# Single-pass output product and eviction, a shorter PE loop with the last product after it, eighteen Q buffers in pairs, and K/V loads through dma_start

A Trainium2 kernel in Tile, reviewed for correctness before it was run.

## The reference

~~~python
import numpy as np
def setup_inputs():
    batch, heads, seq, dim = (8, 12, 1024, 64)
    return {'Q': np.random.randn(batch, heads, seq, dim).astype(np.float32), 'K': np.random.randn(batch, heads, seq, dim).astype(np.float32), 'V': np.random.randn(batch, heads, seq, dim).astype(np.float32), 'stride': 64}
def reference(Q: np.ndarray, K: np.ndarray, V: np.ndarray, stride: int) -> np.ndarray:
    batch, heads, seq, dim = Q.shape
    scale = 1.0 / np.sqrt(dim)
    result = np.zeros_like(V)
    for i in range(seq):
        attend_positions = np.arange(0, seq, stride)
        q = Q[:, :, i:i + 1, :].copy()
        k = K[:, :, attend_positions, :].copy()
        v = V[:, :, attend_positions, :].copy()
        scores = np.einsum('bhqd,bhkd->bhqk', q, k) * scale
        weights = np.exp(scores - np.max(scores, axis=-1, keepdims=True))
        weights = weights / (np.sum(weights, axis=-1, keepdims=True) + 1e-10)
        result[:, :, i, :] = np.einsum('bhqk,bhkd->bhqd', weights, v)[:, :, 0, :]
    return result.astype(np.float32)
import numpy as _np_drawn
_drawn = setup_inputs
def setup_inputs():
    _np_drawn.random.seed(228257001)
    return _drawn()
~~~

## The kernel before

This version passed the check below.

~~~python
import dataclasses
import math
from contextlib import ExitStack
import concourse.bass as bass
import concourse.tile as tile
from concourse import bass_utils, mybir
from concourse._compat import with_exitstack
FP32 = mybir.dt.float32
BF16 = mybir.dt.bfloat16
I16 = mybir.dt.int16
I32 = mybir.dt.int32
AF = mybir.ActivationFunctionType
ALU = mybir.AluOpType
def _ap_with(ap: bass.AP, new_ap, extra_offset: int = 0) -> bass.AP:
    return dataclasses.replace(
        ap, ap=[list(p) for p in new_ap], offset=ap.offset + extra_offset
    )
def _copy(nc, out: bass.AP, in_: bass.AP):
    sides = [
        mybir.BassSymbolicTensorAccessPattern(
            ap=side.ap, dtype=side.dtype, bass_ap=side,
            is_dma=True, for_custom_bir_dma=True,
        )
        for side in (in_, out)
    ]
    return nc.sync.add_instruction(
        mybir.InstDMACopy(
            name=nc.get_next_instruction_name(), engine=mybir.EngineType.SP,
            ins=sides[:1], outs=sides[1:], queue="qSPDynamicHW",
            mode="Copy",
        )
    )
class Program:
    ENGINES = ("PE", "DVE", "ACT", "POOL", "SP")
    def __init__(self, nc, tc):
        self.nc, self.tc, self.ops = nc, tc, []
        self.writer, self.readers = {}, {}
    def op(self, engine, fn, reads=(), writes=(), after=(), lane=None, gate=None, gates=(), times=1, looped=False, last=False):
        i = len(self.ops)
        deps, own = set(after), set()
        for k in reads:
            deps.add(self.writer.get(k))
            own.add(self.writer.get(k))
        for k in writes:
            deps.update(self.readers.get(k, ()))
            deps.add(self.writer.get(k))
            own.add(self.writer.get(k))
        deps.discard(None)
        for k in reads:
            self.readers.setdefault(k, []).append(i)
        for k in writes:
            self.writer[k], self.readers[k] = i, []
        self.ops.append(dict(
            engine=engine, fn=fn, lane=lane or engine, deps=deps, own=own,
            gate=gate, gates=gates, times=times, last=last, looped=looped,
        ))
        return i
    def plan(self):
        known = {e: {} for e in self.ENGINES}
        before = {e: {} for e in self.ENGINES}
        signals = set()
        carriers = {}
        for i, o in enumerate(self.ops):
            if o["gate"]:
                carriers.setdefault(o["gate"], []).extend([i] * o["times"])
        def learn(e, d):
            for k, v in self.ops[d]["done"].items():
                known[e][k] = max(known[e].get(k, -1), v)
        for i, o in enumerate(self.ops):
            e, waits, gate_waits = o["engine"], [], list(o["gates"])
            for gate, n in o["gates"]:
                assert carriers[gate][n - 1] < i, (i, gate, n)
                learn(e, carriers[gate][n - 1])
            for d in sorted(o["deps"], reverse=True):
                p = self.ops[d]
                if p["lane"] == e and (e == "PE" or d not in o["own"]):
                    continue
                if known[e].get(p["lane"], -1) >= d:
                    continue
                assert not o["looped"], ("needs more gates", i, e, d, p["lane"])
                while d is not None and self.ops[d]["gate"]:
                    later = (j for j in range(d + 1, i) if self.ops[j]["lane"] == p["lane"])
                    d = next(later, None)
                if d is None:
                    raise AssertionError(("nothing behind the gate", i, e, p["gate"]))
                else:
                    waits.append(d)
                learn(e, d)
            o["waits"], o["gates"] = waits, gate_waits
            signals.update(waits)
            done = dict(known[e])
            if o["lane"] == e:
                for k, v in before[e].items():
                    done[k] = max(done.get(k, -1), v)
                before[e] = done
            done[o["lane"]] = i
            o["done"] = done
        counts = {}
        for i, o in enumerate(self.ops):
            transfer = o["lane"] != o["engine"]
            o["step"] = 16 if transfer else int(i in signals or o["engine"] == "PE" or o["last"])
            if o["gate"]:
                assert not transfer and i not in signals, (i, o)
                o["step"] = 0
            assert o["step"] or o["gate"] or not o["looped"], (i, o)
            if o["step"]:
                counts[o["lane"]] = counts.get(o["lane"], 0) + o["step"]
            o["count"] = counts.get(o["lane"], 0)
        return counts, list(carriers)
    def emit(self, loop):
        nc = self.nc
        engines = {
            "PE": nc.tensor, "DVE": nc.vector, "ACT": nc.scalar,
            "POOL": nc.gpsimd, "SP": nc.sync,
        }
        counts, names = self.plan()
        sems = {lane: nc.alloc_semaphore(f"at_{lane}") for lane in counts}
        gates = {name: nc.alloc_semaphore(f"gate_{name}") for name in names}
        with self.tc.tile_critical(no_gpsimd_drain=True):
            for e in ("ACT", "DVE", "POOL"):
                engines[e].addr_align(128, max_nops=0)
            begun = False
            for o in self.ops:
                if o["looped"]:
                    if not begun:
                        loop(sems, gates)
                        begun = True
                    continue
                for gate, n in o["gates"]:
                    assert o["engine"] == "PE" and not begun
                    engines[o["engine"]].wait_ge(gates[gate], n)
                for d in o["waits"]:
                    p = self.ops[d]
                    engines[o["engine"]].wait_ge(sems[p["lane"]], p["count"])
                r = o["fn"]()
                if o["gate"]:
                    r.then_inc(gates[o["gate"]], o["times"])
                elif o["step"]:
                    r.then_inc(sems[o["lane"]], o["step"])
            nc.sync.wait_ge(sems["ACT"], counts["ACT"])
        stores = [(sems[lane], n) for lane, n in counts.items() if lane.startswith("out")]
        return stores, [*sems.values(), *gates.values()]
@with_exitstack
def kernel_body(
    ctx: ExitStack,
    tc: tile.TileContext,
    Q: bass.AP,
    K: bass.AP,
    V: bass.AP,
    stride: int,
    out: bass.AP,
):
    nc = tc.nc
    B, H, S, D = Q.shape
    NK = S // stride
    scale = 1.0 / math.sqrt(D)
    P = 128
    HG = 4
    NG = B * H // HG
    NC = NG // 2
    SD = S * D
    TURN = 2
    assert B * H == NG * HG and S == 1024 and D == 64 and NK == 16 and NG % TURN == 0
    BUFS = 16
    RUN = 4
    assert NG % RUN == 0 and BUFS % RUN == 0
    sb = ctx.enter_context(tc.tile_pool(name="sb", bufs=1))
    ps = ctx.enter_context(tc.tile_pool(name="ps", bufs=1, space=bass.MemoryType.PSUM))
    edge = sb.tile([P, 32], FP32, name="edge")
    quads = [sb.tile([P, RUN, 32 * D], FP32, name=f"quad{i}") for i in range(BUFS // RUN)]
    qn = [quads[i // RUN][:, i % RUN] for i in range(BUFS)]
    k_raw = sb.tile([P, NC, D], FP32, name="k_raw")
    k_bf, k_r = [sb.tile([P, NC, D], BF16, name=f"k_half{i}") for i in range(2)]
    v_raw = sb.tile([P, NC, D], FP32, name="v_raw")
    qb = [sb.tile([P, 32 * D], BF16, name=f"qb{i}") for i in range(2)]
    qt = [sb.tile([P, 32 * D], BF16, name=f"qt{i}") for i in range(2)]
    identity = sb.tile([P, P], BF16, name="identity")
    sel = sb.tile([P, 2], FP32, name="sel")
    k_t = sb.tile([P, NG + 4, 2, 4 * NK], BF16, name="k_t")
    v_all = sb.tile([P, NG + 4, 4, D], BF16, name="v_all")
    top = [sb.tile([P, 32], FP32, name=f"top{i}") for i in range(2)]
    low = sb.tile([P, 32, NK], FP32, name="low")
    ex = [sb.tile([P, 32, NK], FP32, name=f"ex{i}") for i in range(2)]
    total = [sb.tile([P, 32], FP32, name=f"total{i}") for i in range(2)]
    rec = [sb.tile([P, 32], FP32, name=f"rec{i}") for i in range(2)]
    wt_all = sb.tile([P, 2, 32, NK], BF16, name="wt_all")
    wt = [wt_all[:, i] for i in range(2)]
    wb_all = sb.tile([P, 2, 8, P], BF16, name="wb_all")
    wb = [wb_all[:, i] for i in range(2)]
    sc_ps = [ps.tile([P, 512], FP32, name=f"sc{i}") for i in range(2)]
    tp_ps = [ps.tile([P, 8, D], BF16, name=f"tp{i}") for i in range(2)]
    o_ps = ps.tile([P, 4, 512], FP32, name="o")
    prog = Program(nc, tc)
    op = prog.op
    def load(g):
        n = 32
        op("SP", lambda: _copy(
            nc, qn[g % BUFS],
            _ap_with(Q, [[HG * SD // n, n], [1, HG * SD // n]], g * HG * SD),
        ), writes=[f"qn{g % BUFS}{h}" for h in range(2)], lane=f"q{g % BUFS}")
    kv_src = [[stride * D, P], [2 * HG * SD, NC], [1, D]]
    def load_rows(name, tile_, src, lane):
        op("SP", lambda: _copy(
            nc, tile_, _ap_with(src, kv_src),
        ), writes=[name], lane=lane)
    load_rows("k_raw", k_raw, K, "k")
    load(0)
    load_rows("v_raw", v_raw, V, "v")
    for g in range(1, BUFS):
        load(g)
    op("POOL", lambda: nc.gpsimd.memset(identity, 0.0), writes=["identity"])
    op("POOL", lambda: nc.gpsimd.affine_select(
        out=identity, in_=identity, compare_op=ALU.not_equal, fill=1.0, base=0,
        pattern=[[-1, P]], channel_multiplier=1,
    ), reads=["identity"], writes=["identity"])
    op("DVE", lambda: nc.vector.memset(k_t, 0.0),
       writes=[f"k_t{c}{s}" for c in range(2) for s in range(4)])
    op("DVE", lambda: nc.vector.memset(wt_all, 0.0), writes=["wt0", "wt1"])
    op("DVE", lambda: nc.vector.memset(wb_all, 0.0),
       writes=[f"wb{i}{a}" for i in range(2) for a in range(2)])
    op("DVE", lambda: nc.vector.tensor_reduce(
        out=sel, in_=identity.rearrange("p (q h k) -> p h q k", h=2, k=NK),
        op=ALU.max, axis=mybir.AxisListType.XY,
    ), reads=["identity"], writes=["sel"])
    op("POOL", lambda: nc.gpsimd.memset(v_all.rearrange("p g s d -> p (g s d)").bitcast(FP32), 0.0),
       writes=[f"v{c}{a}{b}{m}" for c in range(2) for a in range(2) for b in range(2) for m in range(2)] + ["none"])
    def key_rows():
        op("ACT", lambda: nc.scalar.copy(k_bf, k_raw), reads=["k_raw"], writes=["k_bf"])
        op("DVE", lambda: nc.vector.transpose(
            k_r.rearrange("p n d -> p (n d)").bitcast(I32),
            k_bf.rearrange("p n d -> p (n d)").bitcast(I32),
        ), reads=["k_bf"], writes=["k_r"])
    def keys(c, h, engine):
        src, dst = 32 * (2 * c + h // 2), 32 * h
        col = NK * h
        fn = {"DVE": nc.vector.tensor_copy, "ACT": nc.scalar.copy}[engine]
        op(engine, lambda: fn(
            k_t[dst : dst + 32, c : NG : 2, :, col : col + NK],
            k_r[src : src + 32].rearrange(
                "p n (a k f) -> p a n f k", a=2, f=2
            )[:, h % 2],
        ), reads=["k_r"], writes=[f"k_t{c}{h}"])
    parts = (slice(0, 2), slice(2, NC))
    apart = []
    def values(c, a, b, m, engine="POOL"):
        src, dst, part = 32 * (2 * c + b), 32 * (2 * a + b), parts[m]
        fn = {"POOL": nc.gpsimd.tensor_copy, "ACT": nc.scalar.copy}[engine]
        op(engine, lambda: fn(
            v_all[dst : dst + 32, 3 + c + 2 * part.start : 3 + c + 2 * part.stop - 1 : 2, 2 * a + b],
            v_raw[src : src + 32, part],
        ), reads=["v_raw"] + apart * (engine == "POOL"), writes=[f"v{c}{a}{b}{m}"])
        if engine == "POOL":
            apart[:] = [f"v{c}{a}{b}{m}"]
    half = 16 * D
    def cast(g, shared):
        q, b = qn[g % BUFS], qb[g % 2]
        if shared:
            op("ACT", lambda: nc.scalar.copy(b[:, half:], q[:, half:]),
               reads=[f"qn{g % BUFS}1"], writes=[f"qb{g % 2}1"])
            op("POOL", lambda: nc.gpsimd.tensor_copy(out=b[:, 0:half], in_=q[:, 0:half]),
               reads=[f"qn{g % BUFS}0"] + apart, writes=[f"qb{g % 2}0"])
            apart[:] = [f"qb{g % 2}0"]
        else:
            op("POOL", lambda: nc.gpsimd.tensor_copy(out=b, in_=q),
               reads=[f"qn{g % BUFS}{h}" for h in range(2)] + apart,
               writes=[f"qb{g % 2}{h}" for h in range(2)])
            apart[:] = [f"qb{g % 2}0"]
    def transpose(g):
        k_in = {0: "0", 1: "1"}.get(g)
        words = qt[g % 2].bitcast(I32)
        if g >= NG:
            op("DVE", lambda: nc.vector.memset(edge[:, g - NG : g - NG + 1], 0.0), gate="turned", times=1 if g == NG else 3)
            return
        op("DVE", lambda: nc.vector.transpose(
            _ap_with(words, [words.ap[0], [1, 2], [D, 16], [2, 32]]), qb[g % 2].bitcast(I32),
        ), reads=[f"qb{g % 2}0", f"qb{g % 2}1"] + [f"k_t{k_in}{h}" for h in range(4) if k_in],
           writes=[f"qt{g % 2}"], gate="turned")
    def score_products(g, k):
        for i in range(8):
            for f in range(2):
                r = nc.tensor.matmul(
                    sc_ps[g % 2][:, 64 * i : 64 * i + 64],
                    lhsT=_ap_with(qt[g % 2], [qt[g % 2].ap[0], [2, P]], extra_offset=2 * P * i + f),
                    rhs=k_t[:, k, f], start=f == 0, stop=f == 1,
                )
        return r
    def scores(g):
        op("PE", None, reads=[f"qt{g % 2}"] + [f"k_t{g % 2}{h}" for h in range(4)],
           writes=[f"sc{g % 2}"], gates=[("turned", g + 1)], looped=True)
    def largest(g):
        s = sc_ps[g % 2].rearrange("p (t k) -> p t k", k=NK)
        m = top[g % 2]
        op("DVE", lambda: nc.vector.tensor_reduce(
            out=m, in_=s, op=ALU.max, axis=mybir.AxisListType.X,
        ), reads=[f"sc{g % 2}"], writes=[f"top{g % 2}"])
        op("DVE", lambda: nc.vector.tensor_tensor(
            out=low, in0=s, in1=m.unsqueeze(2).to_broadcast([P, 32, NK]), op=ALU.subtract,
        ), reads=[f"sc{g % 2}", f"top{g % 2}"], writes=["low"])
    def raise_(g):
        op("ACT", lambda: nc.scalar.activation(
            out=ex[g % 2], in_=low, func=AF.Exp, bias=0.0, scale=scale,
        ), reads=["low"], writes=[f"ex{g % 2}"])
    def sums(g):
        op("DVE", lambda: nc.vector.tensor_reduce(
            out=total[g % 2], in_=ex[g % 2], op=ALU.add, axis=mybir.AxisListType.X,
        ), reads=[f"ex{g % 2}"], writes=[f"total{g % 2}"])
        op("DVE", lambda: nc.vector.reciprocal(rec[g % 2], total[g % 2]),
           reads=[f"total{g % 2}"], writes=[f"rec{g % 2}"])
    def weights(g):
        op("POOL", lambda: nc.gpsimd.tensor_tensor(
            out=wt[g % 2], in0=ex[g % 2],
            in1=rec[g % 2].unsqueeze(2).to_broadcast([P, 32, NK]), op=ALU.mult,
        ), reads=[f"ex{g % 2}", f"rec{g % 2}"] + [k for k in apart if k[0] == "v"], writes=[f"wt{g % 2}"], gate="weighted", times=1 if g < NG - 1 else 3)
    def turn_products(g):
        for c in range(4):
            r = nc.tensor.transpose(
                tp_ps[g % 2][:, 2 * c : 2 * c + 2].rearrange("p a b -> p (a b)"),
                wt[g % 2][:, 8 * c : 8 * c + 8].rearrange("p t k -> p (t k)"), identity,
            )
        return r
    def turn(g):
        op("PE", None, reads=[f"wt{g % 2}", "identity"], writes=[f"tp{g % 2}"],
           gates=[("weighted", g + 1)] if g >= 0 else [], looped=True)
    def spread(g):
        for a in range(2):
            op("ACT", lambda a=a: nc.scalar.activation(
                out=wb[g % 2][:, :, 64 * a : 64 * a + 64], in_=tp_ps[g % 2],
                func=AF.Copy, scale=sel[:, a : a + 1],
            ), reads=[f"tp{g % 2}", "sel"], writes=[f"wb{g % 2}{a}"])
    def output_products(g, k, n):
        for c in range(2 * n, 2 * n + 2):
            for u in range(2):
                r = nc.tensor.matmul(
                    _ap_with(
                        o_ps, [o_ps.ap[0], [128, 2], [256, 2], [1, D]],
                        extra_offset=512 * c + D * u,
                    ),
                    lhsT=wb[g % 2][:, 2 * c + u],
                    rhs=v_all[:, k].rearrange("p s d -> p (s d)"), start=True, stop=True,
                )
        return r
    def outputs(g, n):
        op("PE", None, reads=[f"wb{g % 2}0", f"wb{g % 2}1"] + [
               f"v{g % 2}{a}{b}{int(g >= 4)}" if 0 <= g < NG else "none" for a in range(2) for b in range(2)
           ], writes=[f"o{n}"], gates=[(f"free{n}", g + 1)] if g >= 0 else [], looped=True)
    def evict(g, n):
        to = qn[g % BUFS].rearrange("p (b c x d) -> p c b (x d)", b=2, c=4, d=D)
        half = slice(2 * n, 2 * n + 2)
        plain = g >= NG - 1 - 2 * n
        ready = [f"wb{(g + 1) % 2}0", f"wb{(g + 1) % 2}1"] * (n == 0)
        op("ACT", lambda: nc.scalar.copy(
            to[:, half], o_ps[:, half].rearrange("p c (b x) -> p c b x", b=2)
        ), reads=[f"o{n}"] + ready, writes=[f"qn{g % BUFS}{n}"],
           gate=None if plain else f"free{n}", last=g == NG - 1 and n == 1)
        if plain:
            free([f"qn{g % BUFS}{n}"], n)
    def free(reads, n):
        op("ACT", lambda: nc.scalar.nop(), reads=reads, gate=f"free{n}")
    def send(g, n):
        return _copy(
            nc,
            _ap_with(out, [[16 * D, P], [2 * SD, 2 * n], [1, 16 * D]], g * HG * SD),
            _ap_with(qn[g % BUFS], [quads[0].ap[0], [1, 1], [1, 32 * n * D]]),
        )
    def store(g, n):
        op("SP", lambda: send(g, n), lane=f"out{g % BUFS // n}of{n}",
           reads=[f"qn{i % BUFS}{h}" for i in range(g, g + n) for h in range(2)])
    def idle(i):
        scores(i)
        turn(i - 2)
        for n in range(2):
            outputs(i - 3, n)
    key_rows()
    for h in range(4):
        keys(0, h, "DVE")
    cast(0, True)
    transpose(0)
    for h in range(4):
        keys(1, h, "ACT")
    for c in range(2):
        for a in range(2):
            for b in range(2):
                values(c, a, b, 0)
    cast(1, True)
    idle(0)
    largest(0)
    raise_(0)
    transpose(1)
    idle(1)
    cast(2, True)
    sums(0)
    weights(0)
    early = dict(
        cast=(0, 1, 2), transpose=(0, 1), scores=(0, 1), largest=(0,), raise_=(0,), sums=(0,),
        weights=(0,),
    )
    small, large = [[(c, a, b, m) for c in range(2) for a in range(2) for b in range(2)] for m in range(2)]
    VALUES = {0: [(*q, "ACT") for q in large[:2]], 1: [(*q, "ACT") for q in large[2:4]]}
    VALUES.update((i + 2, [large[4 + i]]) for i in range(4))
    turns = (NG + 4) // TURN
    STORES = [4, 2, 2, 4, 4, 4, 2, 2]
    assert sum(STORES) == NG
    STORED = {sum(STORES[: i + 1]) - 1: n for i, n in enumerate(STORES)}
    def queue(g):
        if g not in STORED or g == NG - 1:
            return
        store(g - STORED[g] + 1, STORED[g])
        if g == NG - BUFS - 1:
            for n in range(BUFS, NG):
                load(n)
    def at(i, stage, lag):
        g = i - lag
        if g in early.get(stage, ()):
            return
        if stage == "transpose" and 0 <= g < NG + 2:
            transpose(g)
        elif stage == "scores" and 0 <= g < NG + 4:
            scores(g)
        elif stage == "weights" and 0 <= g < NG:
            weights(g)
        elif stage == "turn" and 0 <= g < NG + 2:
            turn(g)
        elif stage in ("outA", "outB") and -1 <= g < NG + 1:
            outputs(g, int(stage == "outB"))
        elif stage == "spread" and 0 <= g < NG:
            spread(g)
        elif stage in ("evA", "evB") and g == -1:
            n = int(stage == "evB")
            free(["wb00", "wb01"], n)
        elif stage in ("evA", "evB") and 0 <= g < NG:
            evict(g, int(stage == "evB"))
        elif stage == "cast" and 0 <= g < NG:
            cast(g, False)
        elif stage == "values" and g in VALUES:
            for q in VALUES[g]:
                values(*q)
        elif 0 <= g < NG and stage in stages:
            stages[stage](g)
    stages = dict(sums=sums, largest=largest, raise_=raise_, queue=queue)
    ORDER = "transpose0 cast-1 turn3 spread3 sums2 values2 weights2 outA4 largest1 evA4 outB4 evB4 scores0 raise_1 queue4".split()
    for i in range(1, NG + 5):
        for step in ORDER:
            name = step.rstrip("-0123456789")
            at(i, name, int(step[len(name):]))
    def pe_stream(sems, gates):
        pe = nc.tensor
        done = sems["PE"]
        pe.sem_inc(gates["weighted"], 2)
        for n in range(2):
            pe.sem_inc(gates[f"free{n}"], 3)
        with pe.Fori(0, turns) as turn_:
            for j in range(TURN):
                i = turn_ * TURN + j
                pe.wait_ge(gates["turned"], j + 1)
                score_products(j, i).then_inc(done, 1)
                pe.wait_ge(gates["weighted"], j + 1)
                turn_products(j).then_inc(done, 1)
                for n in range(2):
                    pe.wait_ge(gates[f"free{n}"], j + 1)
                    output_products(j + 1, i, n).then_inc(done, 1)
            for name in ("turned", "weighted", "free0", "free1"):
                pe.sem_inc(gates[name], -TURN)
    pending, sems = prog.emit(pe_stream)
    with tc.tile_critical(sync_engine=mybir.EngineType.Pool, no_gpsimd_drain=True) as landed:
        for sem, n in pending:
            nc.gpsimd.wait_ge(sem, n)
        nc.clear_and_free_semaphores(sems)
    tc.no_sync_barrier()
    end = send(NG - STORES[-1], STORES[-1])
    tc.declare_no_dep(end.ins, landed, reason="waits for the older stores alone")
_INS = ['Q', 'K', 'V', 'stride']
_OUTS = [((8, 12, 1024, 64), 'float32')]
_NUMBERS = {'stride': 64}
def kernel(**inputs):
    import numpy as _np
    import concourse.bacc as _bacc
    import concourse.tile as _tile
    from concourse import mybir as _mybir
    from concourse.bass_utils import run_bass_kernel_spmd as _run
    nc = _bacc.Bacc("TRN2", target_bir_lowering=False, num_devices=1)
    arrays, args = {}, []
    for name in _INS:
        if name in _NUMBERS:
            args.append(_NUMBERS[name])
            continue
        a = _np.ascontiguousarray(inputs[name])
        if a.dtype.kind in "iu":
            a = a.astype(_np.int64)
        arrays[f"in_{name}_dram"] = a
        args.append(nc.dram_tensor(f"in_{name}_dram", a.shape, _mybir.dt.from_np(a.dtype), kind="ExternalInput").ap())
    for i, (shape, dtype) in enumerate(_OUTS):
        dt = _mybir.dt.from_np(_np.dtype(dtype))
        args.append(nc.dram_tensor(f"out_{i}_dram", shape, dt, kind="ExternalOutput").ap())
    with _tile.TileContext(nc) as tc:
        kernel_body(tc, *args)
    r = _run(nc, [arrays], core_ids=[0])
    got = tuple(r.results[0][f"out_{i}_dram"] for i in range(len(_OUTS)))
    return got[0]
~~~

## The change

The output product of each group becomes one PE step and one ScalarE eviction over all four PSUM banks, guarded by a single `free` gate in place of two half gates. The PE loop shrinks to thirteen turns by issuing the last group's output product after the loop, so trailing idle trips and their extra gate increments go away. The space saved in `k_t` and `v_all`, with the SBUF that was unused, lets the Q ring grow to eighteen buffers held in pairs. Stores go out two groups at a time, and the six late loads follow the stores that release their buffers.

~~~diff
--- before.py
+++ after.py
@@ -160,25 +160,25 @@
     NC = NG // 2
     SD = S * D
     TURN = 2
     assert B * H == NG * HG and S == 1024 and D == 64 and NK == 16 and NG % TURN == 0
-    BUFS = 16
-    RUN = 4
+    BUFS = 18
+    RUN = 2
     assert NG % RUN == 0 and BUFS % RUN == 0
     sb = ctx.enter_context(tc.tile_pool(name="sb", bufs=1))
     ps = ctx.enter_context(tc.tile_pool(name="ps", bufs=1, space=bass.MemoryType.PSUM))
     edge = sb.tile([P, 32], FP32, name="edge")
-    quads = [sb.tile([P, RUN, 32 * D], FP32, name=f"quad{i}") for i in range(BUFS // RUN)]
-    qn = [quads[i // RUN][:, i % RUN] for i in range(BUFS)]
+    pairs = [sb.tile([P, RUN, 32 * D], FP32, name=f"pair{i}") for i in range(BUFS // RUN)]
+    qn = [pairs[i // RUN][:, i % RUN] for i in range(BUFS)]
     k_raw = sb.tile([P, NC, D], FP32, name="k_raw")
     k_bf, k_r = [sb.tile([P, NC, D], BF16, name=f"k_half{i}") for i in range(2)]
     v_raw = sb.tile([P, NC, D], FP32, name="v_raw")
     qb = [sb.tile([P, 32 * D], BF16, name=f"qb{i}") for i in range(2)]
     qt = [sb.tile([P, 32 * D], BF16, name=f"qt{i}") for i in range(2)]
     identity = sb.tile([P, P], BF16, name="identity")
     sel = sb.tile([P, 2], FP32, name="sel")
-    k_t = sb.tile([P, NG + 4, 2, 4 * NK], BF16, name="k_t")
-    v_all = sb.tile([P, NG + 4, 4, D], BF16, name="v_all")
+    k_t = sb.tile([P, NG + 2, 2, 4 * NK], BF16, name="k_t")
+    v_all = sb.tile([P, NG + 3, 4, D], BF16, name="v_all")
     top = [sb.tile([P, 32], FP32, name=f"top{i}") for i in range(2)]
     low = sb.tile([P, 32, NK], FP32, name="low")
     ex = [sb.tile([P, 32, NK], FP32, name=f"ex{i}") for i in range(2)]
     total = [sb.tile([P, 32], FP32, name=f"total{i}") for i in range(2)]
@@ -199,11 +199,10 @@
             _ap_with(Q, [[HG * SD // n, n], [1, HG * SD // n]], g * HG * SD),
         ), writes=[f"qn{g % BUFS}{h}" for h in range(2)], lane=f"q{g % BUFS}")
     kv_src = [[stride * D, P], [2 * HG * SD, NC], [1, D]]
     def load_rows(name, tile_, src, lane):
-        op("SP", lambda: _copy(
-            nc, tile_, _ap_with(src, kv_src),
-        ), writes=[name], lane=lane)
+        op("SP", lambda: nc.sync.dma_start(tile_, _ap_with(src, kv_src)),
+           writes=[name], lane=lane)
     load_rows("k_raw", k_raw, K, "k")
     load(0)
     load_rows("v_raw", v_raw, V, "v")
     for g in range(1, BUFS):
@@ -268,9 +267,9 @@
     def transpose(g):
         k_in = {0: "0", 1: "1"}.get(g)
         words = qt[g % 2].bitcast(I32)
         if g >= NG:
-            op("DVE", lambda: nc.vector.memset(edge[:, g - NG : g - NG + 1], 0.0), gate="turned", times=1 if g == NG else 3)
+            op("DVE", lambda: nc.vector.memset(edge[:, g - NG : g - NG + 1], 0.0), gate="turned")
             return
         op("DVE", lambda: nc.vector.transpose(
             _ap_with(words, [words.ap[0], [1, 2], [D, 16], [2, 32]]), qb[g % 2].bitcast(I32),
         ), reads=[f"qb{g % 2}0", f"qb{g % 2}1"] + [f"k_t{k_in}{h}" for h in range(4) if k_in],
@@ -309,9 +308,9 @@
     def weights(g):
         op("POOL", lambda: nc.gpsimd.tensor_tensor(
             out=wt[g % 2], in0=ex[g % 2],
             in1=rec[g % 2].unsqueeze(2).to_broadcast([P, 32, NK]), op=ALU.mult,
-        ), reads=[f"ex{g % 2}", f"rec{g % 2}"] + [k for k in apart if k[0] == "v"], writes=[f"wt{g % 2}"], gate="weighted", times=1 if g < NG - 1 else 3)
+        ), reads=[f"ex{g % 2}", f"rec{g % 2}"] + [k for k in apart if k[0] == "v"], writes=[f"wt{g % 2}"], gate="weighted")
     def turn_products(g):
         for c in range(4):
             r = nc.tensor.transpose(
                 tp_ps[g % 2][:, 2 * c : 2 * c + 2].rearrange("p a b -> p (a b)"),
@@ -325,11 +324,11 @@
         for a in range(2):
             op("ACT", lambda a=a: nc.scalar.activation(
                 out=wb[g % 2][:, :, 64 * a : 64 * a + 64], in_=tp_ps[g % 2],
                 func=AF.Copy, scale=sel[:, a : a + 1],
-            ), reads=[f"tp{g % 2}", "sel"], writes=[f"wb{g % 2}{a}"])
-    def output_products(g, k, n):
-        for c in range(2 * n, 2 * n + 2):
+            ), reads=[f"tp{g % 2}", "sel"], writes=[f"wb{g % 2}{a}"], gate="free" if a and not g else None)
+    def output_products(g, k):
+        for c in range(4):
             for u in range(2):
                 r = nc.tensor.matmul(
                     _ap_with(
                         o_ps, [o_ps.ap[0], [128, 2], [256, 2], [1, D]],
@@ -338,39 +337,32 @@
                     lhsT=wb[g % 2][:, 2 * c + u],
                     rhs=v_all[:, k].rearrange("p s d -> p (s d)"), start=True, stop=True,
                 )
         return r
-    def outputs(g, n):
-        op("PE", None, reads=[f"wb{g % 2}0", f"wb{g % 2}1"] + [
+    def outputs(g):
+        last = g == NG - 1
+        op("PE", (lambda: output_products(g, g + 3)) if last else None, reads=[f"wb{g % 2}0", f"wb{g % 2}1"] + [
                f"v{g % 2}{a}{b}{int(g >= 4)}" if 0 <= g < NG else "none" for a in range(2) for b in range(2)
-           ], writes=[f"o{n}"], gates=[(f"free{n}", g + 1)] if g >= 0 else [], looped=True)
-    def evict(g, n):
+           ], writes=["o"], gates=[("free", g + 1)] if g >= 0 and not last else [], looped=not last)
+    def evict(g):
         to = qn[g % BUFS].rearrange("p (b c x d) -> p c b (x d)", b=2, c=4, d=D)
-        half = slice(2 * n, 2 * n + 2)
-        plain = g >= NG - 1 - 2 * n
-        ready = [f"wb{(g + 1) % 2}0", f"wb{(g + 1) % 2}1"] * (n == 0)
         op("ACT", lambda: nc.scalar.copy(
-            to[:, half], o_ps[:, half].rearrange("p c (b x) -> p c b x", b=2)
-        ), reads=[f"o{n}"] + ready, writes=[f"qn{g % BUFS}{n}"],
-           gate=None if plain else f"free{n}", last=g == NG - 1 and n == 1)
-        if plain:
-            free([f"qn{g % BUFS}{n}"], n)
-    def free(reads, n):
-        op("ACT", lambda: nc.scalar.nop(), reads=reads, gate=f"free{n}")
+            to, o_ps.rearrange("p c (b x) -> p c b x", b=2)
+        ), reads=["o"], writes=[f"qn{g % BUFS}{n}" for n in range(2)], gate="free" if g < NG - 2 else None,
+           last=g == NG - 1)
     def send(g, n):
         return _copy(
             nc,
             _ap_with(out, [[16 * D, P], [2 * SD, 2 * n], [1, 16 * D]], g * HG * SD),
-            _ap_with(qn[g % BUFS], [quads[0].ap[0], [1, 1], [1, 32 * n * D]]),
+            _ap_with(qn[g % BUFS], [pairs[0].ap[0], [1, 1], [1, 32 * n * D]]),
         )
     def store(g, n):
         op("SP", lambda: send(g, n), lane=f"out{g % BUFS // n}of{n}",
            reads=[f"qn{i % BUFS}{h}" for i in range(g, g + n) for h in range(2)])
     def idle(i):
         scores(i)
         turn(i - 2)
-        for n in range(2):
-            outputs(i - 3, n)
+        outputs(i - 3)
     key_rows()
     for h in range(4):
         keys(0, h, "DVE")
     cast(0, True)
@@ -396,78 +388,72 @@
     )
     small, large = [[(c, a, b, m) for c in range(2) for a in range(2) for b in range(2)] for m in range(2)]
     VALUES = {0: [(*q, "ACT") for q in large[:2]], 1: [(*q, "ACT") for q in large[2:4]]}
     VALUES.update((i + 2, [large[4 + i]]) for i in range(4))
-    turns = (NG + 4) // TURN
-    STORES = [4, 2, 2, 4, 4, 4, 2, 2]
-    assert sum(STORES) == NG
-    STORED = {sum(STORES[: i + 1]) - 1: n for i, n in enumerate(STORES)}
+    turns = (NG + 2) // TURN
     def queue(g):
-        if g not in STORED or g == NG - 1:
-            return
-        store(g - STORED[g] + 1, STORED[g])
-        if g == NG - BUFS - 1:
-            for n in range(BUFS, NG):
-                load(n)
+        if g == NG - 2:
+            store(g, 1)
+        elif g % RUN == RUN - 1 and g < NG - 1:
+            store(g - RUN + 1, RUN)
+            late = BUFS + g - 2 * RUN + 1
+            if BUFS <= late < NG:
+                for n in range(late, late + RUN):
+                    load(n)
     def at(i, stage, lag):
         g = i - lag
         if g in early.get(stage, ()):
             return
         if stage == "transpose" and 0 <= g < NG + 2:
             transpose(g)
-        elif stage == "scores" and 0 <= g < NG + 4:
+        elif stage == "scores" and 0 <= g < NG + 2:
             scores(g)
         elif stage == "weights" and 0 <= g < NG:
             weights(g)
-        elif stage == "turn" and 0 <= g < NG + 2:
+        elif stage == "turn" and 0 <= g < NG:
             turn(g)
-        elif stage in ("outA", "outB") and -1 <= g < NG + 1:
-            outputs(g, int(stage == "outB"))
+        elif stage == "out" and -1 <= g < NG:
+            outputs(g)
         elif stage == "spread" and 0 <= g < NG:
             spread(g)
-        elif stage in ("evA", "evB") and g == -1:
-            n = int(stage == "evB")
-            free(["wb00", "wb01"], n)
-        elif stage in ("evA", "evB") and 0 <= g < NG:
-            evict(g, int(stage == "evB"))
+        elif stage == "evict" and 0 <= g < NG:
+            evict(g)
         elif stage == "cast" and 0 <= g < NG:
             cast(g, False)
         elif stage == "values" and g in VALUES:
             for q in VALUES[g]:
                 values(*q)
         elif 0 <= g < NG and stage in stages:
             stages[stage](g)
     stages = dict(sums=sums, largest=largest, raise_=raise_, queue=queue)
-    ORDER = "transpose0 cast-1 turn3 spread3 sums2 values2 weights2 outA4 largest1 evA4 outB4 evB4 scores0 raise_1 queue4".split()
+    ORDER = "transpose0 cast-1 turn3 spread3 sums2 values2 weights2 out4 largest1 evict4 scores0 raise_1 queue5".split()
     for i in range(1, NG + 5):
         for step in ORDER:
             name = step.rstrip("-0123456789")
             at(i, name, int(step[len(name):]))
     def pe_stream(sems, gates):
         pe = nc.tensor
         done = sems["PE"]
         pe.sem_inc(gates["weighted"], 2)
-        for n in range(2):
-            pe.sem_inc(gates[f"free{n}"], 3)
+        pe.sem_inc(gates["free"], 3)
         with pe.Fori(0, turns) as turn_:
             for j in range(TURN):
                 i = turn_ * TURN + j
                 pe.wait_ge(gates["turned"], j + 1)
                 score_products(j, i).then_inc(done, 1)
                 pe.wait_ge(gates["weighted"], j + 1)
                 turn_products(j).then_inc(done, 1)
-                for n in range(2):
-                    pe.wait_ge(gates[f"free{n}"], j + 1)
-                    output_products(j + 1, i, n).then_inc(done, 1)
-            for name in ("turned", "weighted", "free0", "free1"):
+                pe.wait_ge(gates["free"], j + 1)
+                output_products(j + 1, i).then_inc(done, 1)
+            for name in ("turned", "weighted", "free"):
                 pe.sem_inc(gates[name], -TURN)
     pending, sems = prog.emit(pe_stream)
     with tc.tile_critical(sync_engine=mybir.EngineType.Pool, no_gpsimd_drain=True) as landed:
         for sem, n in pending:
             nc.gpsimd.wait_ge(sem, n)
         nc.clear_and_free_semaphores(sems)
     tc.no_sync_barrier()
-    end = send(NG - STORES[-1], STORES[-1])
+    end = send(NG - 1, 1)
     tc.declare_no_dep(end.ins, landed, reason="waits for the older stores alone")
 _INS = ['Q', 'K', 'V', 'stride']
 _OUTS = [((8, 12, 1024, 64), 'float32')]
 _NUMBERS = {'stride': 64}
~~~

## The check

The check is the build for the chip, then a run in the instruction-level simulator with its race detector on. The run must end, and the outputs must be finite and agree with the reference within bounds. The ways it can end:

A. it passes
B. a data race: two accesses to the same memory (SBUF, PSUM or DRAM) that nothing orders, a PSUM bank conflict among them
C. a semaphore race: a wait that different increments can meet, or an increment or clear that is not ordered with a wait and can change what the wait sees
D. deadlock or hang: instructions wait on each other for ever, whether the build finds the cycle, the simulator stops, or the run times out
E. NaN or inf turns up in an output or on the way
F. wrong values: finite, but they differ from the reference by more than the check allows
G. a read of memory that was never written or still holds another tile's data, or an access out of bounds
H. the build refuses the kernel: no space, an operand or instruction that the hardware rules do not allow, or a check of the builder such as low-precision accumulation
I. the chip stops the program with an error

## The review, before the run

Numbers: NG = 24, `turns` = 13, so the loop trips are i = 0..25.

**PE order against the plan.** The loop issues scores(i), turn(i-2), outputs(i-3). The plan gives `idle(0)`, `idle(1)`, then scores(2), turn(0), outputs(-1), scores(3) and so on up to scores(25), turn(23), outputs(22). That is 78 operations in the same order, so PE counts match. outputs(23) is not looped, follows as count 79, and reads `v_all` index 26 of 27. `k_t` is read up to index 25 of 26.

**Gate counts, 26 waits each.**
- `turned`: 24 transposes plus 2 memsets of `edge`.
- `weighted`: 2 initial plus 24 weights.
- `free`: 3 initial, 1 from `gate="free" if a and not g`, and 22 evictions (`g < NG - 2`).
- All end at zero after thirteen subtractions of 2. outputs(22) takes the 23rd carrier, evict(21).
- outputs(23) waits on the ACT semaphore for evict(22), which is ungated and so can signal.

**`wb` read by outputs(g): least trusted.** The old `ready` reads are gone, so evict(g-1) no longer waits explicitly for spread(g).
- In `ORDER`, `spread3` precedes `evict4`. Both are on ACT, so the `free` increment from evict(g-1) fires after spread(g) completes.
- The Trainium skill's PSUM page states that ScalarE's queue is strict FIFO and that engine-attached updates fire on completion.
- The passing version already relied on this. Its stores waited for a later `raise_` to cover a gated eviction, and only the ScalarE half of cast(1) was waited for on behalf of all four `k_t1` writes.
- For g = 0 the gate sits on the second spread itself.

**`o_ps`.** outputs(g) rewrites four banks only after evict(g-1), through the gate or through the ACT wait for g = 23. evict(g) waits for the PE count. There is no bank overlap.

**`tp` and `sc`.** turn(g) follows outputs(g-2), whose gate implies spread(g-2). scores(24) and scores(25) follow memsets that sit behind largest(22) and largest(23) on DVE.

**"Nothing behind the gate".**
- The next ACT operation after evict(g) is raise_(g+3). For g = 21 it is spread(23), still ahead of store(20,2).
- raise_(22) already knows weights(20) through spread(20) and turn(20).
- No assertion fires.

**Buffer reuse.**
- Loads 18/19, 20/21 and 22/23 come at queue(3), queue(5) and queue(7), at steps 8, 10 and 12.
- load(18) waits for `out0of2` ≥ 16, which is store(0,2), already issued.
- cast(18) comes at step 17 and waits for `q0` ≥ 32. There is no cycle.
- Lanes `out0of2` and `out1of2` are reused only after their first completion has been waited for.
- Stores cover 0–21 in pairs, then 22. `end` sends 23 from buffer 5, after SP's final ACT wait, which evict(23) meets (`last=True`).
- Each pair starts at an even buffer, so 4096 contiguous elements stay inside one tile.

**Space.** The pairs take 147,456 B per partition and everything else about 59,500 B, about 206,980 B in total. The SBUF page gives about 208 KiB usable (212,992 B), so roughly 6 KB remain. This is the second doubtful place.

**Shapes.** In `evict`, both sides are [128, 4, 2, 256], the same rank as before. The last `values` slice, 8:27:2, reaches index 26. The bitcast memset covers 6,912 bf16, an even count. `dma_start` gets matching [128, 12, 64] sides with a unit last step and a 16 increment.

**Initialisation and numerics.** Idle trips read zeroed `wt`, `wb`, `v_all` columns 0–2, and `k_t` columns 24–25. The arithmetic is unchanged.

**Teardown.** evict(23) depends on outputs(23), which follows every gate decrement. The Pool block still waits for every store lane before clearing.

Chances: A 81%, B 5%, C 3%, D 3%, E 1%, F 2%, G 1%, H 4%, I 0%.

Forecast: A.

## The result

The version passed the check. It also gave the right result on a Trainium2 chip.

## Which parts matter

Each of these was run through the same check:

- the change without its part at lines 179 to 272 (from `k_t = sb.tile([P, NG + 4, 2, 4 * NK], BF16, name="k_t")`) of the kernel before: passed the check

## Why

The version passed the simulator check and gave the right result on a chip, so the task is to name what holds each risky place.

**Weights read by the output product.** PE's outputs(g) reads `wb[g % 2]`, which two ScalarE spreads write. The old `ready` reads made the first half's eviction wait for them explicitly, and the change drops those reads.
- `ORDER` still puts `spread3` before `evict4`. In one step these are spread(g) and evict(g-1), both on ScalarE.
- outputs(g) waits for the `free` increment of evict(g-1). `plan` counts that as covering spread(g), because `done[o["lane"]] = i` records the index of evict(g-1) for ScalarE, and `known[e].get(p["lane"], -1) >= d` then holds for the earlier spread(g). Had it not been covered, the `"needs more gates"` assertion would have stopped the build.
- For g = 0 no eviction exists, so `gate="free" if a and not g else None` puts the increment on the second spread.
- A gate on the first spread would leave half of `wb` uncovered, and that same assertion should refuse it (not run).

**The `free` count.** Thirteen turns of two trips make 26 waits, and trip i needs a running total of i + 1.
- The supply is 3 from `pe.sem_inc(gates["free"], 3)`, 1 from spread(0), and 22 evictions under `g < NG - 2`, which gives 26.
- Trip 25 runs outputs(22) and needs the 26th increment, which is evict(21).
- `weighted` is 2 + 24 and `turned` is 24 + 2, also 26 each.
- With `NG - 1` in that test, evict(22) would be gated. No ScalarE operation lies between it and outputs(23), so `"nothing behind the gate"` should be raised (not run).

**The last product outside the loop.** outputs(23) has no gate. It waits on the ordinary ACT semaphore for evict(22), which is ungated and so signals. That wait also covers spread(23), which comes earlier on ScalarE. evict(23) waits for PE count 79: 78 looped operations and this one. `last=g == NG - 1` makes it signal, and SP's final wait meets it.

**PSUM banks.** `o_ps` is one buffer of four banks. For g from 1 on, outputs(g) starts only after evict(g-1), by gate or by ACT wait, and every evict(g) starts only after outputs(g).

**The ring of 18.** The late loads 18/19, 20/21 and 22/23 come with queue(3), queue(5) and queue(7). load(18) waits for store(0,2), which was issued two steps before. Each two-group store starts at an even buffer, so its 4096 elements stay within one tile of `pairs`.

**Sizes.** Trip 25 reads `k_t` column 25 of 26. outputs(23) reads `v_all` column 26 of 27. One column fewer in either would put an index past the end (not run).

**What the left-out part shows.** The change without lines 179 to 272 keeps 28 columns in both tensors, the old K/V loads and the old `times=1 if g == NG else 3`. It passed.
- The 18 buffers therefore also fit with 1,024 more bytes per partition, so the smaller tensors were not needed for space.
- Both forms of the K/V load pass.
- `turned` then receives 28 increments against 26 subtracted, and the surplus of 2 at the end did no harm in that run.

**Not settled.** No run varies the dropped `ready` reads, the single gate or the product after the loop on its own. The account of those rests on the code and on passing runs that carry all three.

## On a chip

This version did give the right result on a Trainium2 chip. One right result does not exclude a rare ordering fault where a `free` increment from evict(g-1) stands for the earlier writes of spread(g). The Trainium skill's PSUM page gives strict FIFO queues on ScalarE and increments on completion, but does not say in so many words that an earlier instruction's writes have landed when a later one signals.

## The review in hindsight

The forecast of A was right. The deciding step was the pair of counts: 26 waits against 3 + 1 + 22 for `free`, and outputs(23) moved onto an ungated ACT wait that evict(22) can signal.

The review also found the removed `ready` reads and closed that place with `spread3` before `evict4`, plus the same reliance in the passing version. It did not cite the lines of `plan` that make this a build-time check: `done[o["lane"]] = i` and the test `known[e].get(p["lane"], -1) >= d`, with `"needs more gates"` behind them.

It called space the second doubtful place, with about 6 KB left. Its sum was sound, and the run with the larger `k_t` and `v_all` confirms that at least 1,024 bytes of that margin were there.

## What to carry to other kernels

When two gates are merged into one and the tail of a loop is moved out, add up every increment against every wait over all trips, initial credits included, and check which operation the last wait really needs. When an explicit wait is dropped, find the later instruction whose signal now stands for it and check that it is a compute instruction or a drain that follows the write on the same engine, or that it comes behind a wait for the write. On SP's or ScalarE's queue, a later DMA does not stand for an earlier one that runs on more DMA engines. When padding columns are removed, compute the highest index of the last trip and of any work placed after the loop.
